# A change to a kernel

A Trainium2 kernel in Tile. Each change is traced through the code before it is run; then its result is given, and at the end why.

## The inputs

From the reference program:

~~~python
D_MODEL = 1024
BATCH = 1
SEQ = 512
DEPTH = 1
DEC_BATCH = 8
DEC_SEQ = 4
PAST_LEN = 4096
PAGE_SIZE = 128
D_CONV = D_MODEL
CONV_K = 31
D_RNN = 5 * D_MODEL // 4
RNN_HEADS = 16
RNN_HEAD_DIM = D_RNN // RNN_HEADS
RNN_CONV_K = 4
RG_C = 8.0
D_FF = 4 * D_MODEL
D_PLE = 256
LN_EPS = 1e-5
DN_ALPHA = (2.0 * DEPTH) ** 0.25
DN_BETA = (8.0 * DEPTH) ** -0.25
OFF_A_VAL = 0
OFF_A_GATE = OFF_A_VAL + D_CONV
OFF_B_X = OFF_A_GATE + D_CONV
OFF_B_GATE = OFF_B_X + D_RNN
OFF_G_A = OFF_B_GATE + D_RNN
OFF_G_B = OFF_G_A + D_MODEL
D_IN = OFF_G_B + D_MODEL
kernel_name = 'conformer_rglru_hybrid_step'
~~~

The reference program's inputs, by name, type and shape:

~~~text
x_prompt: float32 [1, 512, 1024]
x_sample: float32 [8, 4, 1024]
state_conv_a: float32 [1, 8, 30, 1024]
state_conv_b: float32 [1, 8, 3, 1280]
state_h: float32 [1, 8, 1280]
p_prompt: float32 [1, 1, 512, 256]
p_sample: float32 [1, 8, 4, 256]
w_in: float32 [1, 1024, 6656]
w_dw_a: float32 [1, 31, 1024]
b_dw_a: float32 [1, 1024]
ln_a_g: float32 [1, 1024]
ln_a_b: float32 [1, 1024]
w_proj_a: float32 [1, 1024, 1024]
w_dw_b: float32 [1, 4, 1280]
b_dw_b: float32 [1, 1280]
w_rg_a: float32 [1, 16, 80, 80]
b_rg_a: float32 [1, 16, 80]
w_rg_x: float32 [1, 16, 80, 80]
b_rg_x: float32 [1, 16, 80]
rg_lam: float32 [1, 1280]
w_proj_b: float32 [1, 1280, 1024]
w_out: float32 [1, 1024, 1024]
ln1_g: float32 [1, 1024]
ln1_b: float32 [1, 1024]
w_ff1: float32 [1, 1024, 4096]
w_ff2: float32 [1, 4096, 1024]
w_ple_gate: float32 [1, 1024, 1024]
w_ple_proj: float32 [1, 256, 1024]
ln2_g: float32 [1, 1024]
ln2_b: float32 [1, 1024]
~~~

## The kernel

This version passes the check below.

~~~python
import bisect
from contextlib import ExitStack
import concourse.bass as bass
import concourse.tile as tile
from concourse import mybir
from concourse.masks import make_identity
from concourse._compat import with_exitstack
F32 = mybir.dt.float32
F32R = mybir.dt.float32r
AF = mybir.ActivationFunctionType
OP = mybir.AluOpType
AX = mybir.AxisListType
P = 128
SEQ, NB, NS = 512, 8, 4
T = SEQ + NB * NS
D, DR, DFF, DPLE = 1024, 1280, 4096, 256
HEADS, HD = 16, 80
CK, RK = 31, 4
EPS = 1e-5
ALPHA = 2.0 ** 0.25
PB = 256
HALVES = ((256, 288), (0, 256))
SLOTS = 71
RAW_BUFS = 3
SPLIT_BUFS = 4
LOAD_AHEAD = 4
HI_AHEAD = 3
LO_AHEAD = 2
LEAD = 1.0
CONV_FIRST = 18.0
CONV_STEP = 13.0
RG0_DUE = 2
DECAY_LATE = ((0, 0), (0, 1))
LNA = 64
VARA = 68
HB_AT = (36.0, 48.0)
HB_STEP = (0.8, 0.8)
_PAR_A = ("b_dw_a", "ln_a_g", "ln_a_b", "ln1_g", "ln1_b")
_PAR_R = ("w_dw_b", "b_dw_b", "b_rg_a", "b_rg_x", "rg_lam", "state_h")
KT_M0 = (0, 0, 1, 2, 3)
KT_N = (2, 3, 3, 3, 2)
KT_BASE = (0, 256, 640, 1024, 1408)
RG_COLS = (0, 1024, 1664)
class Timed:
    def __init__(self, eng):
        self.eng, self.t = eng, 0.0
    def __getattr__(self, name):
        fn = getattr(self.eng, name)
        def call(out, *args, **kw):
            n = 1
            for d in (args[0] if name == "tensor_reduce" else out).shape[1:]:
                n *= d
            rate = {"reciprocal": 6.4, "tensor_copy": 0.55, "tensor_scalar": 0.6, "memset": 0.3}.get(name, 1.04)
            self.t += (0.02 if name == "memset" else 0.09) + n * rate / 1000.0
            return fn(out, *args, **kw)
        return call
@with_exitstack
def tile_hybrid_step(ctx: ExitStack, tc: tile.TileContext, I, O):
    nc = tc.nc
    ctx.enter_context(tc.manual_schedule())
    cpool = ctx.enter_context(tc.tile_pool(name="const", bufs=1))
    apool = ctx.enter_context(tc.tile_pool(name="act", bufs=SLOTS))
    wpool = ctx.enter_context(tc.tile_pool(name="wts", bufs=1))
    ppool = ctx.enter_context(tc.tile_pool(name="psum", bufs=1, space=bass.MemoryType.PSUM))
    def act(name, dt=F32):
        return apool.tile([P, T], dt, tag="act", name=name)
    def mm_psum(name):
        return ppool.tile([P, 1024], F32, tag="mm", name=name, bufs=3)
    def misc_psum(name):
        return ppool.tile([P, 512], F32, tag="misc", name=name, bufs=2)
    def tok(ps):
        return ps[:, PB:PB + T]
    def tokh(ps, h):
        o, n = HALVES[h]
        return ps[:, PB + o:PB + o + n]
    def cols(t, h):
        o, n = HALVES[h]
        return t[:, o:o + n]
    V, S, G = Timed(nc.vector), nc.scalar, nc.gpsimd
    pe = {"t": 0.0}
    ident = cpool.tile([P, P], F32, name="ident")
    make_identity(nc, ident)
    ones = cpool.tile([P, P], F32R, name="ones")
    eps_t = cpool.tile([P, 1], F32, name="eps_t")
    G.memset(eps_t, EPS)
    ones_f = cpool.tile([P, P], F32, name="ones_f")
    G.memset(ones_f, 1.0 / D)
    S.activation(ones, ones_f, AF.Copy)
    specs = []
    def w_spec(w, row0, nk, col0, ncol):
        src = w[row0:row0 + nk * P, col0:col0 + ncol].rearrange("(k p) m -> p k m", p=P)
        def load(raw):
            nc.sync.dma_start(raw[:, :nk * ncol].rearrange("p (k m) -> p k m", k=nk), src)
        specs.append((load, nk * ncol))
    def rg_spec(g, gate_, part):
        src = I["w_rg"][g, gate_, :, RG_COLS[part]:RG_COLS[part + 1]]
        n = RG_COLS[part + 1] - RG_COLS[part]
        specs.append((lambda raw: nc.sync.dma_start(raw[:, :n], src), n))
    raws, his, splits, held = {}, {}, {}, set()
    state = {"next": 0, "loaded": 0, "hi": 0, "lo": 0, "done": 0}
    def load_raw():
        j = state["loaded"]
        raws[j] = wpool.tile([P, 1024], F32, tag="raw", name=f"raw{j}", bufs=RAW_BUFS)
        specs[j][0](raws[j])
        state["loaded"] += 1
    def parts(j, tag):
        if j in held:
            return [act(f"{tag}{j}_{i}", F32R)[:, :512] for i in range(2)]
        return [wpool.tile([P, 1024], F32R, tag=tag, name=f"{tag}{j}", bufs=SPLIT_BUFS)[:, :specs[j][1]]]
    def pieces(j, ts):
        w = specs[j][1] // len(ts)
        return [(t, raws[j][:, i * w:i * w + w]) for i, t in enumerate(ts)]
    def split_hi():
        j = state["hi"]
        his[j] = parts(j, "hi")
        for t, raw in pieces(j, his[j]):
            S.activation(t, raw, AF.Copy)
        state["hi"] += 1
    def split_lo():
        j = state["lo"]
        lo, hi = parts(j, "lo"), his.pop(j)
        for (t, raw), th_ in zip(pieces(j, lo), hi):
            V.tensor_sub(t, raw, th_.bitcast(F32))
        raws.pop(j)
        splits[j] = (hi, lo)
        state["lo"] += 1
    def in_buffers(j):
        return j - sum(1 for k in held if k < j)
    def may_split(j):
        return j in held or in_buffers(j) < in_buffers(state["done"]) + SPLIT_BUFS
    def advance(i):
        n = len(specs)
        while state["loaded"] < min(n, i + LOAD_AHEAD + 1):
            load_raw()
        while state["hi"] < min(n, i + HI_AHEAD + 1) and may_split(state["hi"]):
            split_hi()
        while state["lo"] < min(state["hi"], i + LO_AHEAD + 1):
            split_lo()
    def next_chunk():
        i = state["next"]
        state["next"] += 1
        need(i)
        for fn in hooks.pop(i, ()):
            fn()
        if i:
            advance(i)
        return splits.pop(i)
    def done(n=1):
        state["done"] += n
        advance(state["next"] - 1)
    beside = []
    hooks = {}
    after = []
    count = [0]
    def put(order, ready, fn, due=None):
        bisect.insort(beside, (order, count[0], pe["t"] + ready, order if due is None else due, fn))
        count[0] += 1
    def chain(order, ready, *lists, due=None):
        for k in range(max(len(q) for q in lists)):
            for q in lists:
                if k < len(q):
                    put(order, ready, q[k], due)
    def pop(ok):
        for i, it in enumerate(beside):
            if ok(it):
                del beside[i]
                it[4]()
                return True
        return False
    def need(chunk):
        while pop(lambda it: it[3] <= chunk):
            pass
    def fill(lead=None):
        while V.t < pe["t"] + (LEAD if lead is None else lead):
            if not pop(lambda it: it[2] <= pe["t"]):
                V.t = pe["t"]
                return
    def mm(ps, w, c0, a, start, stop, halves=(0, 1)):
        passes = ((w[0], a[0]), (w[0], a[1]), (w[1], a[0]))
        for pi, (ww, aa) in enumerate(passes):
            c = c0 % 512 if len(ww) > 1 else c0
            for h in halves:
                nc.tensor.matmul(tokh(ps, h), ww[c0 // 512 if len(ww) > 1 else 0][:, c:c + P], cols(aa, h),
                                 start=start and pi == 0, stop=stop and pi == 2)
                pe["t"] += HALVES[h][1] / 2400.0
    def plan(w, rows, col0, npair):
        for p in range(npair):
            for r in range(0, rows, 4 * P):
                w_spec(w, r, min(4, (rows - r) // P), col0 + 256 * p, 256)
    def pair(acts, mt0, evac, between=None, nkt=None):
        nkt = nkt or len(acts)
        pss = [mm_psum(f"ps{state['next']}_{j}") for j in range(2)]
        for k0 in range(0, nkt, 4):
            w = next_chunk()
            nk = min(4, nkt - k0)
            for j in range(2):
                for k in range(nk):
                    mm(pss[j], w, k * 256 + j * P, acts[k0 + k], k0 + k == 0, k0 + k == nkt - 1)
                if between is not None and k0 == 0:
                    between(j)
                fill()
                if k0 + nk == nkt:
                    evac(mt0 + j, pss[j], None)
            state["done"] += 1
        fns = after[:]
        after.clear()
        for fn in fns:
            fn()
    def by_halves(acts, mt0, nmt, evac, between=None):
        nkt = len(acts)
        chunks = []
        nch = nkt // 4
        for h in range(2):
            for j in range(nmt):
                if h == 0 and j % 2 == 0:
                    for _ in range(nch):
                        chunks.append(next_chunk())
                ps = mm_psum(f"psq{state['next']}_{h}_{j}")
                for k in range(nkt):
                    mm(ps, chunks[(j // 2) * nch + k // 4], (k % 4) * 256 + (j % 2) * P, acts[k],
                       k == 0, k == nkt - 1, halves=(h,))
                fill()
                evac(mt0 + j, ps, h)
                if h == 1 and j % 2:
                    done(nch)
                if between is not None:
                    between(h, j)
    def split_act(src, name, hi_eng=None, lo_eng=None):
        hi, lo = act(name + "h", F32R), act(name + "l", F32R)
        S.activation(hi, src, AF.Copy)
        (lo_eng or V).tensor_sub(lo, src, hi.bitcast(F32))
        return hi, lo
    w_in = I["w_in"][0]
    for p in range(4):
        plan(w_in, D, 1024 + 256 * p, 1)
        plan(w_in, D, 256 * p, 1)
    plan(w_in, D, 2048, 3)
    plan(w_in, D, 3328, 3)
    def plan_rg(g):
        for gate_ in range(2):
            for part in range(2):
                rg_spec(g, gate_, part)
    RG_AT = [len(specs)]
    plan_rg(0)
    plan(w_in, D, 2048 + 768, 2)
    plan(w_in, D, 3328 + 768, 2)
    RG_AT.append(len(specs))
    plan_rg(1)
    plan(w_in, D, 5632, 4)
    PROJ_B = len(specs)
    plan(I["w_proj_b"][0], DR, 0, 4)
    plan(w_in, D, 4608, 4)
    PROJ_A = len(specs)
    plan(I["w_proj_a"][0], D, 0, 4)
    OUT_AT = len(specs)
    plan(I["w_out"][0], D, 0, 4)
    held.update(range(OUT_AT + 4, OUT_AT + 8))
    for j in range(2):
        w_spec(I["w_ple_proj"][0], 0, 2, 512 * j, 512)
    held.update(range(len(specs) + 4, len(specs) + 8))
    plan(I["w_ple_gate"][0], D, 0, 4)
    ff_order = [(1, 0), (1, 1), (2, 0), (1, 2), (2, 1), (1, 3), (2, 2), (2, 3)]
    for kind, q in ff_order:
        if kind == 1:
            plan(I["w_ff1"][0], D, 1024 * q, 4)
        else:
            for p in range(4):
                for r in range(2):
                    w_spec(I["w_ff2"][0], 1024 * q + 512 * r, 4, 256 * p, 256)
    held.update(range(len(specs) - 4, len(specs)))
    x = []
    x_raw = {}
    def load_x(cts):
        for ct in cts:
            x_raw[ct] = act(f"xr{ct}")
            nc.sync.dma_start(x_raw[ct], I["x"][P * ct:P * ct + P])
    def split_x(cts):
        for ct in cts:
            x.append(split_act(x_raw.pop(ct), f"x{ct}"))
    load_x([0])
    load_raw()
    load_x(range(1, 4))
    load_raw()
    load_x(range(4, 8))
    load_raw()
    split_hi()
    split_x([0])
    split_lo()
    split_x(range(1, 4))
    split_hi()
    split_lo()
    split_x(range(4, 8))
    names_a = _PAR_A
    NA = CK + len(names_a)
    par_a = cpool.tile([P, NA, 8], F32, name="par_a")
    ctx_a = [apool.tile([P, 2, NB, CK - 1 + NS], F32, tag="act", name=f"ctx_a{j}") for j in range(4)]
    R_OFF = {"w_dw_b": 24, "b_dw_b": 28, "b_rg_a": 29, "b_rg_x": 30, "rg_lam": 31, "state_h": 32}
    NR_ = 40
    par_r = cpool.tile([P, NR_, 10], F32, name="par_r")
    ctx_b = cpool.tile([P, 10, NB, RK - 1 + NS], F32, name="ctx_b")
    c2 = cpool.tile([P, 10], F32, name="c2")
    nc4 = cpool.tile([P, 10], F32, name="nc4")
    hl = cpool.tile([P, 10, 1 + NB], F32, name="hl")
    def A(name, ct):
        j = CK + names_a.index(name)
        return par_a[:, j, ct:ct + 1]
    def R(name, ct, k=0):
        j = R_OFF[name] + k
        return par_r[:, j, ct:ct + 1]
    stage = {}
    def load_params():
        for t, n in ((par_a, "par_a"), (par_r, "par_r")):
            nc.sync.dma_start(t, I[n])
    def load_states():
        for j in range(4):
            stage[j] = act(f"sst{j}")
            nc.sync.dma_start(stage[j][:, :2 * NB * (CK - 1)].rearrange("p (c r) -> p c r", c=2),
                              I["state_a"][:, 2 * j:2 * j + 2])
    def place_states():
        G.tensor_copy(ctx_b[:, :, :, 0:RK - 1], par_r[:, 0:24, :].rearrange("p (b r) c -> p c b r", r=RK - 1))
        for j in range(4):
            S.activation(ctx_a[j][:, :, :, 0:CK - 1],
                         stage[j][:, :2 * NB * (CK - 1)].rearrange("p (c b r) -> p c b r", c=2, r=CK - 1), AF.Copy)
    def param_math():
        lam = par_r[:, R_OFF["rg_lam"], :]
        def small(n):
            return cpool.tile([P, 10], F32, name=n)
        nl, al, e, d, z, z2, s = (small(n) for n in ("nl", "al", "e", "d", "z", "z2", "s"))
        V.tensor_scalar(nl, lam, -1.0, None, op0=OP.mult)
        V.tensor_max(al, lam, nl)
        S.activation(e, al, AF.Exp, scale=-1.0)
        V.tensor_scalar(d, e, 2.0, None, op0=OP.add)
        V.reciprocal(d, d)
        V.tensor_mul(z, e, d)
        V.tensor_mul(z2, z, z)
        V.tensor_scalar(s, z2, 1.0 / 19.0, 1.0 / 17.0, op0=OP.mult, op1=OP.add)
        for k in (15, 13, 11, 9, 7, 5, 3, 1):
            V.tensor_mul(s, s, z2)
            V.tensor_scalar(s, s, 1.0 / k, None, op0=OP.add)
        V.tensor_mul(s, s, z)
        V.tensor_scalar(nl, nl, 0.0, None, op0=OP.max)
        V.scalar_tensor_tensor(s, s, 2.0, nl, op0=OP.mult, op1=OP.add)
        V.tensor_scalar(c2, s, 4.0, None, op0=OP.mult)
        V.tensor_scalar(nc4, s, -8.0, None, op0=OP.mult)
    class Norm:
        def __init__(self, name, tiles, total):
            self.n, self.t, self.total = name, tiles, total
            self.mu, self.rs = {}, {}
            self.v = None
            self.s2 = None
            self.sq = {}
        def mean_prep(self, h):
            if self.s2 is None:
                self.s2 = (act(self.n + "sh", F32R), act(self.n + "sl", F32R))
            S.activation(cols(self.s2[0], h), cols(self.total, h), AF.Copy)
            V.tensor_sub(cols(self.s2[1], h), cols(self.total, h), cols(self.s2[0], h).bitcast(F32))
        def _mm(self, pair_, h, nm):
            ps = misc_psum(self.n + nm + str(h))
            o, n = HALVES[h]
            for i in range(2):
                nc.tensor.matmul(ps[:, :n], ones, cols(pair_[i], h), start=i == 0, stop=i == 1)
            return ps[:, :n]
        def mean_mm(self, h):
            self.mu[h] = self._mm(self.s2, h, "mu")
        def center(self, h, ct):
            if self.v is None:
                self.v = act(self.n + "v")
            d = cols(self.t[ct], h)
            V.tensor_sub(d, d, self.mu[h])
            if ct == 0:
                S.activation(cols(self.v, h), d, AF.Square)
            else:
                if (ct, "sq") not in self.sq:
                    self.sq[ct, "sq"] = act(f"{self.n}sq{ct}")
                S.activation(cols(self.sq[ct, "sq"], h), d, AF.Square)
        def add_sq(self, h, ct):
            if ct:
                V.tensor_add(cols(self.v, h), cols(self.v, h), cols(self.sq[ct, "sq"], h))
        def var_prep(self, h):
            S.activation(cols(self.s2[0], h), cols(self.v, h), AF.Copy)
            V.tensor_sub(cols(self.s2[1], h), cols(self.v, h), cols(self.s2[0], h).bitcast(F32))
        def var_mm(self, h):
            ps = self._mm(self.s2, h, "va")
            S.activation(cols(self.v, h), ps, AF.Sqrt, bias=eps_t)
            V.reciprocal(cols(self.v, h), cols(self.v, h))
        def norm(self, h, ct, eng=None):
            d = cols(self.t[ct], h)
            (eng or V).tensor_mul(d, d, cols(self.v, h))
    sg, u, ca = [None] * 8, [None] * 8, [None] * 8
    sum_a = [None]
    out_a = {}
    todo = []
    def evac_gate_a(mt, ps, h):
        sg[mt] = act(f"sg{mt}")
        S.activation(sg[mt], tok(ps), AF.Sigmoid)
    def evac_val_a(mt, ps, h):
        u[mt] = act(f"u{mt}")
        V.tensor_mul(u[mt], tok(ps), sg[mt])
        sg[mt] = None
        G.tensor_copy(st_u[:, mt, :], u[mt][:, SEQ - (CK - 1):SEQ])
        G.tensor_copy(ctx_a[mt // 2][:, mt % 2, :, CK - 1:], u[mt][:, SEQ:].rearrange("p (b t) -> p b t", t=NS))
        todo.append(lambda: queue_conv_a(mt))
        if mt > 1:
            while todo:
                todo.pop(0)()
    conv_steps = []
    def queue_conv_a(ct):
        def wk(k):
            return par_a[:, k, ct:ct + 1]
        prod = {}
        def products():
            for t in range(NS):
                if t % 2 == 0:
                    prod[t // 2] = apool.tile([P, NB, 2, CK], F32, tag="act", name=f"prod{ct}_{t}")
                G.tensor_mul(prod[t // 2][:, :, t % 2, :], ctx_a[ct // 2][:, ct % 2, :, t:t + CK],
                             par_a[:, 0:CK, ct].unsqueeze(1).to_broadcast([P, NB, CK]))
        def reduce(t):
            cv = conv_s[:, ct, :].rearrange("p (b t) -> p b t", t=NS)
            V.tensor_reduce(cv[:, :, 2 * t:2 * t + 2], prod[t], op=OP.add, axis=AX.X)
        def first():
            ca[ct] = act(f"ca{ct}")
            S.activation(ca[ct][:, :SEQ], u[ct][:, :SEQ], AF.Identity, scale=wk(CK - 1), bias=A("b_dw_a", ct))
            S.activation(ca[ct][:, SEQ:], conv_s[:, ct, :], AF.Identity, bias=A("b_dw_a", ct))
        def tap(k):
            s = CK - 1 - k
            V.scalar_tensor_tensor(ca[ct][:, s:SEQ], u[ct][:, :SEQ - s], wk(k), ca[ct][:, s:SEQ],
                                   op0=OP.mult, op1=OP.add)
        def last():
            if ct == 0:
                sum_a[0] = act("sum_a")
                V.tensor_copy(sum_a[0], ca[ct])
            else:
                G.tensor_add(sum_a[0], sum_a[0], ca[ct])
        t = CONV_FIRST + CONV_STEP * (ct // 2)
        products()
        chain(6 + 2.2 * ct, 4.0, [lambda t=t: reduce(t) for t in range(2)])
        conv_steps.append((first, [lambda k=k: tap(k) for k in range(CK - 1)] + [last]))
        if ct % 2:
            for f, _ in conv_steps[-2:]:
                put(t, 9.0, f, LNA)
            chain(t, 12.0, conv_steps[-2][1], conv_steps[-1][1], due=LNA)
    conv_s = cpool.tile([P, 8, NB * NS], F32, name="conv_s")
    st_u = cpool.tile([P, 8, CK - 1], F32, name="st_u")
    def store_a():
        nc.sync.dma_start(O[2], st_u)
        for j in range(4):
            nc.sync.dma_start(O[5][:, 2 * j:2 * j + 2], ctx_a[j])
    load_params()
    load_raw()
    load_states()
    load_raw()
    for p in range(4):
        pair(x, 2 * p, evac_gate_a)
        pair(x, 2 * p, evac_val_a)
        if p == 0:
            place_states()
            param_math()
            while todo:
                todo.pop(0)()
    put(20, 8.0, store_a)
    bx, cb, cbs, gate, hb = [None] * 10, [None] * 10, [None] * 10, [None] * 10, [None] * 10
    conv_b_steps, conv_b_due = [], []
    def evac_bx(mt, ps, h):
        bx[mt] = act(f"bx{mt}")
        S.activation(bx[mt], tok(ps), AF.Copy)
        G.tensor_copy(ctx_b[:, mt, :, RK - 1:], bx[mt][:, SEQ:].rearrange("p (b t) -> p b t", t=NS))
        G.tensor_copy(tb[:, mt, :], bx[mt][:, SEQ - 3:SEQ])
        conv_b(mt)
        if mt % 2:
            conv_b_sample(mt - 1)
        dl = RG_AT[mt // 5] - (4 if mt % 5 < 3 else 2) - (2 if mt < 5 else 0)
        conv_b_steps.append([lambda k=k: conv_tap_b(mt, k) for k in range(RK - 1)]
                            + [lambda: put(dl + 2, 1.5, lambda: split_cb(mt))])
        if mt % 2:
            chain(min(dl, conv_b_due[-1]), 2.5, conv_b_steps[-2], conv_b_steps[-1])
        conv_b_due.append(dl)
    def split_cb(ct):
        hi = act(f"cb{ct}h", F32R)
        S.activation(hi, cb[ct], AF.Copy)
        def rest():
            lo = act(f"cb{ct}l", F32R)
            V.tensor_sub(lo, cb[ct], hi.bitcast(F32))
            cbs[ct] = (hi, lo)
        put(RG_AT[ct // 5] - 1, 1.0, rest)
    def conv_tap_b(ct, k):
        s = RK - 1 - k
        V.scalar_tensor_tensor(cb[ct][:, s:SEQ], bx[ct][:, :SEQ - s], par_r[:, R_OFF["w_dw_b"] + k, ct:ct + 1], cb[ct][:, s:SEQ],
                               op0=OP.mult, op1=OP.add)
    def conv_b(ct):
        cb[ct] = act(f"cb{ct}")
        S.activation(cb[ct][:, :SEQ], bx[ct][:, :SEQ], AF.Identity, scale=R("w_dw_b", ct, RK - 1),
                     bias=R("b_dw_b", ct))
    def conv_b_sample(c0):
        ws = R_OFF["w_dw_b"]
        acc_, t = (cpool.tile([P, 2, NB, NS], F32, tag=f"cbs{i}", name=f"cbs{i}_{c0}", bufs=1) for i in range(2))
        for k in range(RK):
            w = par_r[:, ws + k, c0:c0 + 2].unsqueeze(2).unsqueeze(3).to_broadcast([P, 2, NB, NS])
            G.tensor_mul(t if k else acc_, ctx_b[:, c0:c0 + 2, :, k:k + NS], w)
            if k:
                G.tensor_add(acc_, acc_, t)
        for j in range(2):
            G.tensor_scalar(cb[c0 + j][:, SEQ:].rearrange("p (b t) -> p b t", t=NS), acc_[:, j], R("b_dw_b", c0 + j),
                            None, op0=OP.add)
    tb = cpool.tile([P, 10, RK - 1], F32, name="tb")
    def store_b():
        nc.sync.dma_start(O[3], tb)
        nc.sync.dma_start(O[6], ctx_b)
    for p in range(3):
        pair(x, 2 * p, evac_bx)
    def evac_bgate(mt, ps, h):
        gate[mt] = act(f"gate{mt}")
        S.activation(gate[mt], tok(ps), AF.Gelu_apprx_tanh)
    for p in range(3):
        pair(x, 2 * p, evac_bgate)
    th, sq, aa, gg = ([None] * 10 for _ in range(4))
    def rg_group(g):
        b0 = 5 * g
        def prod(mt, w, isx):
            ps = mm_psum(f"rg{g}_{mt}_{isx}")
            kts = [k for k in range(5) if KT_M0[k] <= mt < KT_M0[k] + KT_N[k]]
            for k in kts:
                c0 = KT_BASE[k] - RG_COLS[k > 2] + (mt - KT_M0[k]) * P
                mm(ps, w[0 if k < 3 else 1], c0, cbs[b0 + k], k == kts[0], k == kts[-1])
            ct = b0 + mt
            if not isx:
                th[ct] = act(f"th{ct}")
                S.activation(th[ct], tok(ps), AF.Sigmoid, bias=R("b_rg_a", ct))
            else:
                gg[ct] = act(f"gg{ct}")
                S.activation(gg[ct], tok(ps), AF.Sigmoid, bias=R("b_rg_x", ct))
                G.tensor_mul(gg[ct], gg[ct], cb[ct])
            fill()
        def decay_act(mt):
            ct = b0 + mt
            aa[ct] = act(f"aa{ct}")
            S.activation(aa[ct], th[ct], AF.Exp, scale=nc4[:, ct:ct + 1])
            S.activation(th[ct], th[ct], AF.Tanh, scale=c2[:, ct:ct + 1])
        def roots(mt):
            ct = b0 + mt
            sq[ct] = act(f"sq{ct}")
            S.activation(sq[ct], th[ct], AF.Sqrt)
        def finish(ct, dl, due):
            hi = act(f"hb{ct}h", F32R)
            S.activation(hi, gate[ct], AF.Copy)
            def rest():
                lo = act(f"hb{ct}l", F32R)
                V.tensor_sub(lo, gate[ct], hi.bitcast(F32))
                hb[ct] = (hi, lo)
            put(dl, 1.0, rest, due)
        def scan(mt, dl, due):
            ct = b0 + mt
            t8 = cpool.tile([P, NB], F32, tag="t8", name=f"t8_{ct}", bufs=2)
            a0 = aa[ct][:, SEQ::NS]
            def last():
                V.tensor_tensor_scan(sq[ct], aa[ct], gg[ct], 0.0, op0=OP.mult, op1=OP.add)
                G.tensor_copy(hl[:, ct, :], sq[ct][:, SEQ - 1::NS])
                G.tensor_mul(gate[ct], gate[ct], sq[ct])
                put(dl, 3.0, lambda: finish(ct, dl, due), due)
            return [
                lambda: V.scalar_tensor_tensor(aa[ct], aa[ct], 1.0, th[ct], op0=OP.add, op1=OP.mult),
                lambda: V.scalar_tensor_tensor(sq[ct], aa[ct], -2.0, sq[ct], op0=OP.add, op1=OP.mult),
                lambda: V.memset(sq[ct][:, 0:1], -1.0),
                lambda: V.tensor_scalar(aa[ct], aa[ct], -1.0, 1.0, op0=OP.mult, op1=OP.add),
                lambda: V.scalar_tensor_tensor(gg[ct], gg[ct], -1.0, sq[ct], op0=OP.mult, op1=OP.mult),
                lambda: V.tensor_mul(t8, a0, par_r[:, R_OFF["state_h"]:R_OFF["state_h"] + NB, ct]),
                lambda: V.tensor_add(gg[ct][:, SEQ::NS], gg[ct][:, SEQ::NS], t8),
                lambda: V.memset(a0, 0.0),
                last]
        for isx in (1, 0):
            w = [next_chunk(), next_chunk()]
            for mt in range(5):
                prod(mt, w, isx)
                if mt > 2:
                    done()
        seq = [None] * DECAY_LATE[g][0] + [lambda: [decay_act(mt) for mt in range(5)]] + [None] * DECAY_LATE[g][1] + [
            lambda: [roots(mt) for mt in range(5)], lambda: scans(g, scan)]
        def run(q):
            while q:
                fn = q.pop(0)
                if fn is None:
                    after.append(lambda: run(q))
                    return
                fn()
        run(seq)
    def scans(g, scan):
        for mts in ((0, 1), (2, 3), (4,)):
            b0 = 5 * g
            dl = HB_AT[g] + mts[0] * HB_STEP[g]
            due = PROJ_B + (b0 + mts[0]) // 4 if g else RG_AT[1] + RG0_DUE
            chain(dl, 11.0 + 0.5 * mts[0], *[scan(mt, dl, due) for mt in mts], due=due)
    rg_group(0)
    for p in range(3, 5):
        pair(x, 2 * p, evac_bx)
    put(36, 6.0, store_b)
    for p in range(3, 5):
        pair(x, 2 * p, evac_bgate)
    rg_group(1)
    lna = Norm("lna", ca, None)
    cas = [None] * 8
    def lna_center():
        lna.total = None
        seq = [(h, ct) for ct in range(8) for h in range(2)]
        for i, (h, ct) in enumerate(seq):
            put(LNA + 1 + 0.05 * i, 1.5, lambda h=h, ct=ct: lna.center(h, ct), LNA + 1.2 + 0.15 * i)
            if i:
                put(LNA + 1.02 + 0.05 * i, 1.5, lambda h=seq[i - 1][0], ct=seq[i - 1][1]: lna.add_sq(h, ct),
                    LNA + 1.2 + 0.15 * i)
        put(LNA + 2, 1.5, lambda: lna.add_sq(1, 7), VARA - 0.5)
    def lna_out(ct):
        V.tensor_mul(ca[ct], ca[ct], lna.v)
        y, s = act(f"lay{ct}"), act(f"las{ct}")
        S.activation(y, ca[ct], AF.Identity, scale=A("ln_a_g", ct), bias=A("ln_a_b", ct))
        S.activation(s, y, AF.Sigmoid)
        G.tensor_mul(y, y, s)
        def hi_part():
            hi = act(f"cas{ct}h", F32R)
            S.activation(hi, y, AF.Copy)
            def rest():
                lo = act(f"cas{ct}l", F32R)
                V.tensor_sub(lo, y, hi.bitcast(F32))
                cas[ct] = (hi, lo)
            put(PROJ_A - 0.2 + 0.02 * ct, 1.5, rest, PROJ_A + ct // 4)
        put(PROJ_A - 0.5 + 0.02 * ct, 3.5, hi_part, PROJ_A - 0.5 + ct // 4)
    def lna_mean():
        lna.total = sum_a[0]
        for h in range(2):
            lna.mean_prep(h)
    def lna_mean_mm():
        for h in range(2):
            lna.mean_mm(h)
        lna_center()
    def lna_var():
        for h in range(2):
            lna.var_prep(h)
    def lna_var_mm():
        for h in range(2):
            lna.var_mm(h)
        for ct in range(8):
            put(VARA + 1 + 0.02 * ct, 5.0, lambda ct=ct: lna_out(ct), PROJ_A - 0.8 + ct // 4)
    hooks.update({LNA: [lna_mean], LNA + 1: [lna_mean_mm], VARA: [lna_var], VARA + 1: [lna_var_mm]})
    sb = [None] * 8
    def evac_gb(mt, ps, h):
        sb[mt] = act(f"sb{mt}")
        S.activation(sb[mt], tok(ps), AF.Sigmoid)
    for p in range(4):
        pair(x, 2 * p, evac_gb)
    def evac_projb(mt, ps, h):
        V.tensor_mul(sb[mt], tok(ps), sb[mt])
    put(60, 10.0, lambda: nc.sync.dma_start(O[4], hl))
    for p in range(4):
        pair(hb, 2 * p, evac_projb, nkt=10)
    hb = None
    sa = [None] * 8
    def evac_ga(mt, ps, h):
        sa[mt] = act(f"sa{mt}")
        S.activation(sa[mt], tok(ps), AF.Sigmoid)
    for p in range(4):
        pair(x, 2 * p, evac_ga)
    mix = [None] * 8
    def evac_proja(mt, ps, h):
        V.tensor_mul(sa[mt], tok(ps), sa[mt])
        G.tensor_add(sa[mt], sa[mt], sb[mt])
        def hi_part():
            hi = act(f"mix{mt}h", F32R)
            S.activation(hi, sa[mt], AF.Copy)
            def rest():
                lo = act(f"mix{mt}l", F32R)
                V.tensor_sub(lo, sa[mt], hi.bitcast(F32))
                mix[mt] = (hi, lo)
            put(OUT_AT + mt // 4 - 0.5, 0.6, rest)
        put(OUT_AT + mt // 4 - 0.7, 1.5, hi_part)
    for p in range(4):
        pair(cas, 2 * p, evac_proja)
    cas = ca = None
    res = [None] * 8
    sum1 = act("sum1")
    x_raw.update({mt: act(f"xres{mt}") for mt in range(8)})
    for mt in range(8):
        nc.sync.dma_start(x_raw[mt], I["x"][P * mt:P * mt + P])
    def evac_out(mt, ps, h):
        if res[mt] is None:
            res[mt] = act(f"res{mt}")
        r, st = cols(res[mt], h), cols(sum1, h)
        V.scalar_tensor_tensor(r, cols(x_raw[mt], h), ALPHA, tokh(ps, h), op0=OP.mult, op1=OP.add)
        if mt == 0:
            G.tensor_copy(st, r)
        else:
            V.tensor_add(st, st, r)
    pin = []
    p_raw = [act(f"pr{t}") for t in range(2)]
    for t in range(2):
        nc.sync.dma_start(p_raw[t], I["p"][P * t:P * t + P])
    for t in range(2):
        pin.append(split_act(p_raw[t], f"p{t}"))
    ln1 = Norm("ln1", res, sum1)
    x1 = [(act(f"x1h{c}", F32R), act(f"x1l{c}", F32R)) for c in range(8)]
    def center(n, h, cts):
        for ct in cts:
            n.center(h, ct)
            if ct:
                n.add_sq(h, ct - 1)
        if cts[-1] == 7:
            n.add_sq(h, 7)
    def finish1(h, cts):
        def lo(ct):
            V.tensor_sub(cols(x1[ct][1], h), cols(res[ct], h), cols(x1[ct][0], h).bitcast(F32))
        for ct in cts:
            ln1.norm(h, ct)
            r = cols(res[ct], h)
            S.activation(r, r, AF.Identity, scale=A("ln1_g", ct), bias=A("ln1_b", ct))
            S.activation(cols(x1[ct][0], h), r, AF.Copy)
            if ct > cts[0]:
                lo(ct - 1)
        lo(cts[-1])
    def between1(h, j):
        if h == 0 and j == 7:
            ln1.mean_prep(0)
        if h == 1:
            if j == 0:
                ln1.mean_mm(0)
            if j < 3:
                center(ln1, 0, ((0, 1, 2), (3, 4, 5), (6, 7))[j])
            if j == 2:
                ln1.var_prep(0)
            if j == 3:
                ln1.var_mm(0)
            if j in (4, 5):
                finish1(0, range(4 * j - 16, 4 * j - 12))
            if j == 7:
                ln1.mean_prep(1)
    by_halves(mix, 0, 8, evac_out, between1)
    pp = [None] * 8
    for j in range(2):
        w = next_chunk()
        for c in range(4):
            ps = mm_psum(f"pps{j}_{c}")
            for k in range(2):
                mm(ps, w, k * 512 + c * P, pin[k], k == 0, k == 1)
            i = 4 * j + c
            pp[i] = act(f"pp{i}")
            S.activation(pp[i], tok(ps), AF.Copy)
            if i == 1:
                ln1.mean_mm(1)
            if 1 <= i < 5:
                center(ln1, 1, (2 * i - 2, 2 * i - 1))
            if i == 4:
                ln1.var_prep(1)
            if i == 6:
                ln1.var_mm(1)
        done()
    finish1(1, range(4))
    acc = [act(f"acc{c}") for c in range(8)]
    def evac_ple(mt, ps, h):
        a = cols(acc[mt], h)
        S.activation(a, tokh(ps, h), AF.Sigmoid)
        V.tensor_mul(a, a, cols(pp[mt], h))
        V.scalar_tensor_tensor(a, cols(res[mt], h), ALPHA, a, op0=OP.mult, op1=OP.add)
    def between2(h, j):
        if h == 0 and j == 0:
            finish1(1, range(4, 8))
    by_halves(x1, 0, 8, evac_ple, between2)
    res = pp = None
    hid = {}
    def evac_ff1(q):
        hid[q] = [None] * 8
        def f(mt, ps, h):
            t = act(f"ff{q}_{mt}")
            S.activation(t, tok(ps), AF.Relu)
            S.activation(t, t, AF.Square)
            hid[q][mt] = split_act(t, f"hid{q}_{mt}")
        return f
    def evac_ff2(mt, ps, h):
        a = acc[mt] if h is None else cols(acc[mt], h)
        V.tensor_add(a, a, tok(ps) if h is None else tokh(ps, h))
    yp = O[0]
    ys = O[1]
    rows = {}
    stats = {}
    def turn(ps, t, cts, c0):
        nr = P if t < 4 else 32
        for ct in cts:
            nc.tensor.transpose(ps[:nr, c0 + P * (ct % 4):c0 + P * (ct % 4) + P],
                                acc[ct][:, P * t:P * t + nr], ident)
        return ps[:nr, c0:c0 + 512]
    def span(ps, t, a, b):
        return ps[:P if t < 4 else 32, a:b]
    def row_stats(t, j, ps):
        nr = P if t < 4 else 32
        if t not in stats:
            stats[t] = (cpool.tile([P, 3, 6], F32, tag="bn", name=f"bn{t}", bufs=3),
                        cpool.tile([P, 2], F32, tag="mv", name=f"mv{t}", bufs=3))
        V.bn_stats(stats[t][0][:nr, j, :], ps)
    def row_scale(t, n):
        nr = P if t < 4 else 32
        bn, mv = stats[t]
        V.bn_aggr(mv[:nr], bn[:nr, 0:n])
        S.activation(mv[:nr, 1:2], mv[:nr, 1:2], AF.Sqrt, bias=eps_t[:nr])
        V.reciprocal(mv[:nr, 1:2], mv[:nr, 1:2])
    def row_out(t, j, ps, beside_vector=False):
        nr = P if t < 4 else 32
        mean, scale = stats[t][1][:nr, 0:1], stats[t][1][:nr, 1:2]
        c = slice(512 * j, 512 * j + 512)
        g, b = rows["g"][:nr, c], rows["b"][:nr, c]
        y = act(f"y{t}_{j}")[:nr, :512]
        if beside_vector:
            shift = cpool.tile([P, 1], F32, name=f"shift{t}")
            V.scalar_tensor_tensor(shift[:nr], mean, -1.0, scale, op0=OP.mult, op1=OP.mult)
            S.activation(y, ps, AF.Identity, scale=scale, bias=shift[:nr])
            G.tensor_mul(y, y, g)
            G.tensor_add(y, y, b)
        else:
            V.scalar_tensor_tensor(y, ps, mean, g, op0=OP.subtract, op1=OP.mult)
            V.scalar_tensor_tensor(y, y, scale, b, op0=OP.mult, op1=OP.add)
        nc.sync.dma_start((yp[P * t:P * t + P] if t < 4 else ys)[:, c], y)
    def tile_out(t):
        ps = mm_psum(f"yo{t}")
        parts = [turn(ps, t, range(4 * j, 4 * j + 4), 512 * j) for j in range(2)]
        for j in range(2):
            row_stats(t, j, parts[j])
        row_scale(t, 2)
        for j in range(2):
            row_out(t, j, parts[j])
    early = {}
    def between3(h, j):
        if h == 1 and j == 0:
            for nm in ("g", "b"):
                rows[nm] = wpool.tile([P, D], F32, tag="raw", name=f"rows_{nm}", bufs=RAW_BUFS)
                nc.sync.dma_start(rows[nm], I["ln2_" + nm].to_broadcast([P, D]))
        if h == 1 and j in (1, 3, 5):
            tile_out((4, 2, 3)[j // 2])
        if h == 1 and j == 4:
            for t in (0, 1):
                early[t] = turn(misc_psum(f"ye{t}"), t, range(4), 0)
                row_stats(t, 0, early[t])
    for kind, q in ff_order:
        if kind == 1:
            e = evac_ff1(q)
            for p in range(4):
                pair(x1, 2 * p, e)
        elif q < 3:
            for p in range(4):
                pair(hid[q], 2 * p, evac_ff2)
            hid[q] = None
        else:
            by_halves(hid[q], 0, 8, evac_ff2, between3)
    ps = mm_psum("yo01")
    for cts in (range(4, 7), range(7, 8)):
        for t in (0, 1):
            turn(ps, t, cts, 512 * t)
            row_stats(t, cts[0] // 3, span(ps, t, 512 * t + P * (cts[0] - 4), 512 * t + P * (cts[-1] - 3)))
    for t in (0, 1):
        row_scale(t, 3)
    row_out(0, 0, early[0], True)
    row_out(0, 1, span(ps, 0, 0, 512))
    row_out(1, 0, early[1])
    row_out(1, 1, span(ps, 1, 512, 1024))
_WEIGHTS = ("w_in", "w_proj_a", "w_proj_b", "w_out", "w_ff1", "w_ff2", "w_ple_gate",
            "w_ple_proj")
_OUTS = [(SEQ, D), (NB * NS, D), (P, 8, CK - 1), (P, 10, RK - 1), (P, 10, 1 + NB),
         (P, 8, NB, CK - 1 + NS), (P, 10, NB, RK - 1 + NS)]
def layout(inputs):
    import numpy as np
    n = {k: np.asarray(v) for k, v in inputs.items()}
    def per_channel(names, d):
        rows = np.concatenate([n[k].reshape(-1, d) for k in names])
        return rows.reshape(-1, d // P, P).transpose(2, 0, 1)
    out = {k: n[k] for k in _WEIGHTS}
    out["x"] = np.concatenate([n["x_prompt"].reshape(SEQ, D), n["x_sample"].reshape(-1, D)]).T
    out["p"] = np.concatenate([n["p_prompt"].reshape(SEQ, DPLE), n["p_sample"].reshape(-1, DPLE)]).T
    out["par_a"] = per_channel(("w_dw_a",) + _PAR_A, D)
    out["par_r"] = per_channel(("state_conv_b",) + _PAR_R, DR)
    out["state_a"] = n["state_conv_a"].reshape(NB * (CK - 1), 8, P).transpose(2, 1, 0)
    rg = out["w_rg"] = np.zeros((2, 2, P, RG_COLS[-1]), np.float32)
    for i, k in enumerate(("w_rg_x", "w_rg_a")):
        for h in range(HEADS):
            g, r0, r1 = h // 8, h % 8 * HD, h % 8 * HD + HD
            for kt in range(r0 // P, (r1 - 1) // P + 1):
                a, b = max(r0, kt * P), min(r1, kt * P + P)
                c = KT_BASE[kt] + r0 - KT_M0[kt] * P
                rg[g, i, a - kt * P:b - kt * P, c:c + HD] = n[k].reshape(HEADS, HD, HD)[h, a - r0:b - r0]
    out["ln2_g"], out["ln2_b"] = n["ln2_g"], n["ln2_b"]
    return {k: np.ascontiguousarray(v) for k, v in out.items()}
def unlay(o):
    import numpy as np
    def rows(a, d):
        return np.ascontiguousarray(a.reshape(P, d // P, -1).transpose(2, 1, 0).reshape(-1, d))
    y, ys, ap, bp, h, as_, bs = o
    return (y.reshape(1, SEQ, D), ys.reshape(NB, NS, D), rows(ap, D)[None, None], rows(bp, DR)[None, None],
            rows(h[:, :, 0:1], DR)[None],
            rows(as_[..., NS:], D).reshape(1, NB, CK - 1, D), rows(bs[..., NS:], DR).reshape(1, NB, RK - 1, DR),
            rows(h[:, :, 1:], DR)[None])
def kernel(**inputs):
    import numpy as _np
    import concourse.bacc as _bacc
    from concourse.bass_utils import run_bass_kernel_spmd as _run
    nc = _bacc.Bacc("TRN2", target_bir_lowering=False, num_devices=1)
    arrays, ins = {}, {}
    for name, a in layout(inputs).items():
        arrays[f"in_{name}_dram"] = a
        ins[name] = nc.dram_tensor(f"in_{name}_dram", a.shape, F32, kind="ExternalInput").ap()
    outs = [nc.dram_tensor(f"out_{i}_dram", s, F32, kind="ExternalOutput").ap() for i, s in enumerate(_OUTS)]
    with tile.TileContext(nc) as tc:
        tile_hybrid_step(tc, ins, outs)
    r = _run(nc, [arrays], core_ids=[0])
    return unlay([_np.asarray(r.results[0][f"out_{i}_dram"]) for i in range(len(_OUTS))])
~~~

## The check

Each version is built for the chip and then run in the instruction-level simulator with its race detector on. The run must end, and the outputs must be finite and agree with the reference within bounds. A version can fail by a data race, a semaphore race, a deadlock, NaN or inf, wrong values, a read of memory that it has not written, or a refusal by the build. The simulator fills memory that was never written with NaN and refuses most reads of bytes that still belong to an earlier tile. Tile gives a tile its slot at its first write; tiles of one tag take their slots in the order in which the code first writes them, while other ready work may be reordered; a deadlock over slots is found when the kernel is built.

## Change 1, to the kernel above

~~~diff
--- before.py
+++ after.py
@@ -96,7 +96,7 @@
         src = I["w_rg"][g, gate_, :, RG_COLS[part]:RG_COLS[part + 1]]
         n = RG_COLS[part + 1] - RG_COLS[part]
         specs.append((lambda raw: nc.sync.dma_start(raw[:, :n], src), n))
-    raws, his, splits, held = {}, {}, {}, set()
+    raws, his, splits, held, fast = {}, {}, {}, set(), set()
     state = {"next": 0, "loaded": 0, "hi": 0, "lo": 0, "done": 0}
     def load_raw():
         j = state["loaded"]
@@ -130,11 +130,12 @@
         return j in held or in_buffers(j) < in_buffers(state["done"]) + SPLIT_BUFS
     def advance(i):
         n = len(specs)
-        while state["loaded"] < min(n, i + LOAD_AHEAD + 1):
+        more = 2 if i in fast else 0
+        while state["loaded"] < min(n, i + LOAD_AHEAD + 1 + more):
             load_raw()
-        while state["hi"] < min(n, i + HI_AHEAD + 1) and may_split(state["hi"]):
+        while state["hi"] < min(n, i + HI_AHEAD + 1 + more) and may_split(state["hi"]):
             split_hi()
-        while state["lo"] < min(state["hi"], i + LO_AHEAD + 1):
+        while state["lo"] < min(state["hi"], i + LO_AHEAD + 1 + more):
             split_lo()
     def next_chunk():
         i = state["next"]
@@ -254,7 +255,8 @@
     plan(I["w_proj_a"][0], D, 0, 4)
     OUT_AT = len(specs)
     plan(I["w_out"][0], D, 0, 4)
-    held.update(range(OUT_AT + 4, OUT_AT + 8))
+    held.update(range(OUT_AT + 4, OUT_AT + 10))
+    fast.update(range(OUT_AT + 2, OUT_AT + 16))
     for j in range(2):
         w_spec(I["w_ple_proj"][0], 0, 2, 512 * j, 512)
     held.update(range(len(specs) + 4, len(specs) + 8))
@@ -657,9 +659,16 @@
     for p in range(4):
         pair(x, 2 * p, evac_ga)
     mix = [None] * 8
+    p_raw = []
+    def load_rest():
+        load_x(range(8))
+        for t in range(2):
+            p_raw.append(act(f"pr{t}"))
+            nc.sync.dma_start(p_raw[t], I["p"][P * t:P * t + P])
+    hooks[PROJ_A + 2] = [load_rest]
     def evac_proja(mt, ps, h):
         V.tensor_mul(sa[mt], tok(ps), sa[mt])
-        G.tensor_add(sa[mt], sa[mt], sb[mt])
+        (G if mt < 6 else V).tensor_add(sa[mt], sa[mt], sb[mt])
         def hi_part():
             hi = act(f"mix{mt}h", F32R)
             S.activation(hi, sa[mt], AF.Copy)
@@ -674,9 +683,6 @@
     cas = ca = None
     res = [None] * 8
     sum1 = act("sum1")
-    x_raw.update({mt: act(f"xres{mt}") for mt in range(8)})
-    for mt in range(8):
-        nc.sync.dma_start(x_raw[mt], I["x"][P * mt:P * mt + P])
     def evac_out(mt, ps, h):
         if res[mt] is None:
             res[mt] = act(f"res{mt}")
@@ -687,11 +693,6 @@
         else:
             V.tensor_add(st, st, r)
     pin = []
-    p_raw = [act(f"pr{t}") for t in range(2)]
-    for t in range(2):
-        nc.sync.dma_start(p_raw[t], I["p"][P * t:P * t + P])
-    for t in range(2):
-        pin.append(split_act(p_raw[t], f"p{t}"))
     ln1 = Norm("ln1", res, sum1)
     x1 = [(act(f"x1h{c}", F32R), act(f"x1l{c}", F32R)) for c in range(8)]
     def center(n, h, cts):
@@ -701,31 +702,31 @@
                 n.add_sq(h, ct - 1)
         if cts[-1] == 7:
             n.add_sq(h, 7)
-    def finish1(h, cts):
-        def lo(ct):
-            V.tensor_sub(cols(x1[ct][1], h), cols(res[ct], h), cols(x1[ct][0], h).bitcast(F32))
+    def finish1(h, cts, lo_cts):
         for ct in cts:
             ln1.norm(h, ct)
             r = cols(res[ct], h)
             S.activation(r, r, AF.Identity, scale=A("ln1_g", ct), bias=A("ln1_b", ct))
             S.activation(cols(x1[ct][0], h), r, AF.Copy)
-            if ct > cts[0]:
-                lo(ct - 1)
-        lo(cts[-1])
+        for ct in lo_cts:
+            V.tensor_sub(cols(x1[ct][1], h), cols(res[ct], h), cols(x1[ct][0], h).bitcast(F32))
     def between1(h, j):
+        if h == 0 and j in (3, 5):
+            t = j // 2 - 1
+            pin.append(split_act(p_raw[t], f"p{t}"))
         if h == 0 and j == 7:
             ln1.mean_prep(0)
         if h == 1:
             if j == 0:
                 ln1.mean_mm(0)
-            if j < 3:
-                center(ln1, 0, ((0, 1, 2), (3, 4, 5), (6, 7))[j])
-            if j == 2:
+            if j < 2:
+                center(ln1, 0, ((0, 1, 2, 3), (4, 5, 6, 7))[j])
+            if j == 1:
                 ln1.var_prep(0)
             if j == 3:
                 ln1.var_mm(0)
-            if j in (4, 5):
-                finish1(0, range(4 * j - 16, 4 * j - 12))
+            if j > 2:
+                finish1(0, range(2 * j - 6, min(8, 2 * j - 4)), range(max(0, 2 * j - 8), 2 * j - 6))
             if j == 7:
                 ln1.mean_prep(1)
     by_halves(mix, 0, 8, evac_out, between1)
@@ -748,7 +749,6 @@
             if i == 6:
                 ln1.var_mm(1)
         done()
-    finish1(1, range(4))
     acc = [act(f"acc{c}") for c in range(8)]
     def evac_ple(mt, ps, h):
         a = cols(acc[mt], h)
@@ -756,8 +756,8 @@
         V.tensor_mul(a, a, cols(pp[mt], h))
         V.scalar_tensor_tensor(a, cols(res[mt], h), ALPHA, a, op0=OP.mult, op1=OP.add)
     def between2(h, j):
-        if h == 0 and j == 0:
-            finish1(1, range(4, 8))
+        if h == 0 and j < 5:
+            finish1(1, range(2 * j, min(8, 2 * j + 2)), range(max(0, 2 * j - 2), 2 * j))
     by_halves(x1, 0, 8, evac_ple, between2)
     res = pp = None
     hid = {}
~~~

### Trace

1. Hunks in order.
 - `fast` is a new set; `advance` adds `more = 2` to the raw, hi and lo limits when `i in fast`. Tags "raw" (3 slots), "hi" and "lo" (4 each) and "act" (71).
 - `held` grows to OUT_AT+4..OUT_AT+9, so both w_ple_proj chunks move to act tiles; `fast` is OUT_AT+2..OUT_AT+15.
 - `load_rest`, hooked at PROJ_A+2, replaces the x reload and the p load (10 act tiles, SP queue).
 - `evac_proja` adds on V for mt 6 and 7.
 - The p splits move into `between1`, h 0, j 3 and 5.
 - `finish1` takes `lo_cts`; `between1` and `between2` spread it out; centring of half 0 takes two steps; `finish1(1, range(4))` goes.

2. Spec numbers. w_in gate/value pairs give 16 chunks, bx and bgate 12 (28), RG 4 (32), then 8 (40), RG 4 (44), 8 (52 = PROJ_B), proj_b 4·3 = 12 (64), 8 (72 = PROJ_A), 8 (80 = OUT_AT). ple_proj is 88 and 89, ple_gate 90..97, with the last four held. Hook keys in use are 64, 65, 68 and 69; 74 collides with none, and `next_chunk` pops it before any `evac_out`.

3. Are x_raw and p_raw written before they are read? `split_x` popped the first entries; at chunk 74 `load_x(range(8))` fills all eight again and `p_raw` gets two. `evac_out` first reads `x_raw[0]` at chunk 80 or later, and `split_act(p_raw[t], ...)` runs with t = 3//2-1 = 0 and 5//2-1 = 1. `pin` is complete before the ple_proj loop. Closed; DMA waits come from Tile.

4. Held ple_proj layout. `parts` returns two 512-wide act tiles; `pieces` cuts the 1024-wide raw in two. The read is at `k * 512 + c * P`: `c0 // 512` = k and `c0 % 512` = 128c. k=1, c=3 reads tile 1, columns 384..511. Correct.

5. Does the deeper prefetch starve the split buffers? At i = 82 `done` is 80. Let B = in_buffers(80). Loads 86, 87 and 88 are issued; 86 needs raw 83 free (its lo came in `advance(81)`), 87 needs raw 84, whose lo is issued in this same call on V. lo 84 needs only hi 84, already issued, so SP waits for V and V does not wait for that load.
 hi runs to 87, lo to 86. At i = 87: hi 88 and 89 are held; chunk 90 has in_buffers B+4, not below B+4, so it stops. Loads reach 93; raw 93 waits for raw 90. After h 1, j 1, `done(2)` gives limit B+6: chunks 90 and 91 split, and lo goes to 91, freeing raw 90. After j 3, chunk 92 (B+6 < B+8) gets hi. At i = 88, hi 93 (B+7 < B+8) and lo 92; at i = 89, lo 93. Each chunk is in `splits` before its `pop`.

6. Leaving the fast range: i = 95 loads to 101; 98 has B+8 against B+4+4 and waits; raw 101 waits for raw 98. The first `done(2)` in h 1 of ple_gate sets done to 92, limit B+10, so 98 and 99 split. Later `done` calls, up to 98, release more. SP holds nothing behind load 101 that this work needs. No cycle.

7. V as the adder for mt 6 and 7: operands are SBUF F32 tiles, two tensor inputs, and the following `hi_part` reads sa through tracked tiles. Legal.

8. LayerNorm half 0. j 0 centres 0..3, j 1 centres 4..7 with add_sq 3..7, then `var_prep(0)`; `var_mm(0)` at j 3 precedes `finish1`. By hand: j 3 cts 0,1, lo none; j 4 cts 2,3, lo 0,1; j 5 cts 4,5, lo 2,3; j 6 cts 6,7, lo 4,5; j 7 cts `range(8, 8)`, lo 6,7. All x1 half-0 columns are written before `by_halves(x1, ...)`. Meanwhile `evac_out` writes half 1 of res, columns 0..255, disjoint from 256..543.

9. Half 1. `var_mm(1)` is at i 6 of the ple loop. `between2`: j 0 cts 0,1; j 1 cts 2,3, lo 0,1; j 3 cts 6,7, lo 4,5; j 4 lo 6,7. During h 0 the matmuls use `halves=(0,)` and `evac_ple` reads half 0 only. The first half-1 read comes after j 7. The removed `finish1` call therefore leaves nothing unwritten.

10. Act slots, the serious question. x's 16 tiles end before PROJ_A. At chunk 74: sa 8, sb 6, cas 16, mix up to 4, x_raw 8, p_raw 2 = 44. At the end of h 0 in out: mix 16, x_raw 8, pin 4, sum1 1, res 8, s2 2, held 6·4 = 24: 63. h 1, j 1: x_raw 6, v 1, sq 7: 69. j 3: x_raw 4, x1 2: 69. j 4: 16 + 3 + 4 + 1 + 8 + 2 + 24 + 1 + 7 + 6 (x1 hi 4, lo 2) = 72. That is one above 71.

11. Does the 72nd, the lo of x1[1], deadlock? It stalls V. The next frees that do not need V are held chunks 84 and 85, last read by the h 1, j 5 matmuls. Those need a "mm" PSUM slot: three slots, so j 5 takes that of j 2, whose evacuation precedes the stalled subtraction on V. Between j 4 and j 5 PE has no LayerNorm matmul; `mean_mm(1)` comes later. mix and chunks 84 and 85 are already written. PE finishes j 5, eight slots come free, V resumes. After that: j 5 67, j 6 70, j 7 at most 71. The same kind of wait on a later-coded release occurs at load 5 before lo 2.

12. Later: ple_proj with pp 8, x1 16, res 8, held 8, pin 4, sq 7, v and s2 3 = 54 plus ple_gate's held tiles; ple_gate with acc 8, held 16, x1 16, res 8, pp 8, v 1 = 57. Both fit.

13. PSUM "misc" keeps the order mu0, va0, mu1, va1 over two slots; mu0's readers end at j 1, well before mu1. No new bank sharing.

14. Weighing: values and coverage are complete, and the prefetch has no cycle. The riskiest access is the first write of x1[1]'s lo at 72 tiles against 71; the matmuls of h 1, j 5, free of V's stall, release `held` chunks 84 and 85 and close it. How the builder treats manual ordering there is not printed, which leaves a small deadlock risk. The forecast is a pass.

Verdict before the run: it passes the check (chance of passing: 80 in 100).

### Result

The version deadlocked.

~~~text
DeadlockException: Deadlock detected!
Tile raw87_5665 (needed by I-5666, InstDMACopy from kernel.py::93) is waiting for a slot of tag 'raw' of pool 'wts' (bufs=3); all of that tag's slots are held by raw84_5587, raw85_5599, raw86_5663.
If the tiles on a line above must be live at the same time, raise bufs= for their tag or give some of them another tag.
  line 902, in kernel: with tile.TileContext(nc) as tc:
~~~

## Trying a fix

The message leaves `raw87` without a slot while `raw84`, `raw85` and `raw86` hold all 3. Step 5 overlooked the order of "act". `advance(81)` ends at load 85, hi 84, lo 83. With `more = 2`, `advance(82)` codes loads 86 to 88, then hi 85 to 87, then lo 84 to 86. All these chunks are in `held`, so their parts are "act" tiles, first written in code order. Thus lo 84 follows hi 87; hi 87 reads `raw87`; load 87 needs `raw84`; only lo 84 frees that. The cycle closes whatever the number of free act slots. A repair can code lo 84 before hi 87. Raising the three limits together, one chunk at a time, does this at the jump and keeps the deeper prefetch; later fast calls advance by at most one held chunk.

~~~diff
--- before.py
+++ after.py
@@ -131,11 +131,11 @@
     def advance(i):
         n = len(specs)
-        more = 2 if i in fast else 0
-        while state["loaded"] < min(n, i + LOAD_AHEAD + 1 + more):
-            load_raw()
-        while state["hi"] < min(n, i + HI_AHEAD + 1 + more) and may_split(state["hi"]):
-            split_hi()
-        while state["lo"] < min(state["hi"], i + LO_AHEAD + 1 + more):
-            split_lo()
+        for more in range(3 if i in fast else 1):
+            while state["loaded"] < min(n, i + LOAD_AHEAD + 1 + more):
+                load_raw()
+            while state["hi"] < min(n, i + HI_AHEAD + 1 + more) and may_split(state["hi"]):
+                split_hi()
+            while state["lo"] < min(state["hi"], i + LO_AHEAD + 1 + more):
+                split_lo()
     def next_chunk():
         i = state["next"]
~~~

At 82 the order becomes load 86, hi 85, lo 84; load 87, hi 86, lo 85; load 88, hi 87, lo 86, so each load finds its slot freed by earlier code. Chunks 94 to 97 advance singly. The patch adds no tile. The remaining risk is the count of 72 act tiles against 71 at h 1, j 4, which the first deadlock could have hidden; the matmuls of j 5 should release chunks 84 and 85. A pass is likely. Chance of passing: 79 in 100.

The patched version passed the check.

The run confirms that the first deadlock is gone and that no second one was hidden behind it; the 72 act tiles of step 10 did not stop the build. It does not prove any hunk alone, and the patched version was not run on a chip. The patch cures the fault: SP, S and V each keep their order of loads, hi and lo splits, only the first writes of "act" interleave, and the deeper prefetch stays whole.

## Why change 1 failed

The deciding rule is the one given with the check: tiles of one tag are first written in code order. A later-coded release need not deadlock; it fails here because its own first write must follow that of a tile whose data waits for the release.

In the passing kernel the limits rise one chunk with each step of `i`: `advance(83)` issues load 87, and `advance(82)` has already coded lo 84. Unheld chunks are protected besides by the separate tags "hi" and "lo".

On a chip. The build stops while the instructions are being ordered, so no program exists and nothing reaches a chip.

The trace in hindsight. Step 5 went wrong. It had the slot dependency and the ranges right, but argued "SP waits for V and V does not wait for that load", because "lo 84 needs only hi 84". What it did not test was the tile each split writes: `return [act(f"{tag}{j}_{i}", F32R)[:, :512] for i in range(2)]` serves hi and lo alike. Steps 1 and 2 had listed the tags and the held chunks.

Step 11's example, load 5 before lo 2, does not carry over to lo 84: chunk 2 is not held, so its lo has a tag of its own.

Step 5 also leaves out hi 94 at i = 89, where the limit is 89+4+2 = 95; this is harmless. Step 10's count of 72 tiles against 71 recounts the same; the patched version keeps those lines and builds, so that demand was not a fault there. Step 14's "the prefetch has no cycle" falls with step 5.

To carry over. When a change codes a load before the work that frees its slot, check that work against the tiles written before it under the same tag and against what precedes it on its engine: a later-coded release is safe only if neither order puts it behind a user of the new load.
